# A change to a kernel

A Trainium2 kernel in Tile for eight cores. Each change is traced through the code before it is run; then its result is given, and at the end why.

## The inputs

From the reference program:

~~~python
D_MODEL = 1024
BATCH = 1
SEQ = 1024
DEPTH = 1
PLE_DIM = 256
HEAD_DIM = 64
DIFF_HEADS = 4
DIFF_QK = 2 * HEAD_DIM
DIFF_V = 2 * HEAD_DIM
DIFF_WIDTH = DIFF_HEADS * DIFF_V
DIL_HEADS = 8
DIL_WIDTH = DIL_HEADS * HEAD_DIM
DIL_PATTERNS = ((128, 1), (512, 4), (2048, 16))
MIX_WIDTH = DIFF_WIDTH + DIL_WIDTH
Q_BLOCK = 128
NORM_EPS = 1e-6
MASK_VALUE = -1e30
IN_SPLIT_SIZES = (
    DIFF_HEADS * DIFF_QK,
    DIFF_HEADS * DIFF_QK,
    DIFF_WIDTH,
    DIL_WIDTH,
    DIL_WIDTH,
    DIL_WIDTH,
    MIX_WIDTH,
)
IN_WIDTH = sum(IN_SPLIT_SIZES)
IN_SPLIT_IDX = tuple(int(v) for v in np.cumsum(IN_SPLIT_SIZES)[:-1])
kernel_name = "hymba_diff_dilated_alibi_ple_encoder"
_drawn_inputs = setup_float32
def setup_float32(seed: int = 0) -> dict:
    key = jax.random.key(0)
    ks = jax.random.split(key, 20)
    f32 = jnp.float32
    def gain(k, n):
        return 1.0 + 0.02 * jax.random.normal(k, (DEPTH, n), f32)
    return {
        "x": jax.random.normal(ks[0], (BATCH, SEQ, D_MODEL), f32),
        "p": jax.random.normal(ks[1], (DEPTH, BATCH, SEQ, PLE_DIM), f32),
        "mix_norm_g": gain(ks[2], D_MODEL),
        "w_in": jax.random.normal(ks[3], (DEPTH, D_MODEL, IN_WIDTH), f32) * D_MODEL ** -0.5,
        "diff_q_norm_g": gain(ks[4], HEAD_DIM),
        "diff_k_norm_g": gain(ks[5], HEAD_DIM),
        "lambda_q1": 0.1 * jax.random.normal(ks[6], (DEPTH, HEAD_DIM), f32),
        "lambda_k1": 0.1 * jax.random.normal(ks[7], (DEPTH, HEAD_DIM), f32),
        "lambda_q2": 0.1 * jax.random.normal(ks[8], (DEPTH, HEAD_DIM), f32),
        "lambda_k2": 0.1 * jax.random.normal(ks[9], (DEPTH, HEAD_DIM), f32),
        "diff_sub_norm_g": gain(ks[10], DIFF_V),
        "dil_q_norm_g": gain(ks[11], HEAD_DIM),
        "dil_k_norm_g": gain(ks[12], HEAD_DIM),
        "w_out": jax.random.normal(ks[13], (DEPTH, MIX_WIDTH, D_MODEL), f32) * MIX_WIDTH ** -0.5,
        "ple_norm_g": gain(ks[14], D_MODEL),
        "w_ple_gate": jax.random.normal(ks[15], (DEPTH, D_MODEL, D_MODEL), f32) * D_MODEL ** -0.5,
        "w_ple_proj": jax.random.normal(ks[16], (DEPTH, PLE_DIM, D_MODEL), f32) * PLE_DIM ** -0.5,
    }
def setup_float32(seed=0):
    import zlib
    import numpy as np
    out = dict(_drawn_inputs(seed))
    spreads = {}
    factors = {'mix_norm_g': 4.633,
     'diff_q_norm_g': 8.0,
     'diff_k_norm_g': 8.0,
     'lambda_q1': 7.445,
     'lambda_k2': 8.0,
     'diff_sub_norm_g': 24.464,
     'dil_q_norm_g': 8.0,
     'dil_k_norm_g': 8.0,
     'ple_norm_g': 200.0,
     'p': 3.675,
     'w_ple_gate': 5.254,
     'w_ple_proj': 3.681}
    for name, (base, spread) in spreads.items():
        noise = np.random.default_rng([zlib.crc32(name.encode()), seed]).standard_normal(out[name].shape)
        drawn = base * np.exp(spread * noise) if base else spread * noise
        out[name] = __import__('jax').numpy.asarray(drawn.astype(out[name].dtype))
    for name, factor in factors.items():
        out[name] = (out[name] * factor).astype(out[name].dtype)
    return out
def setup_inputs():
    return {k: jnp.asarray(v).astype(jnp.bfloat16) for k, v in setup_float32(0).items()}
~~~

## The kernel

This version passes the check below. Lines that stand in the diff are not repeated here, as marked.

~~~python
import numpy as np
from concourse import mybir
import concourse.bass as bass
from concourse.libnrt import PhysicalAddress
from concourse.replica_groups import get_dma_mask_from_physical, logical_to_physical_core_id
F32 = mybir.dt.float32
F16 = mybir.dt.float16
BF = mybir.dt.bfloat16
AF = mybir.ActivationFunctionType
ALU = mybir.AluOpType
AX = mybir.AxisListType
G = [list(range(8))]
EPS = 1e-6
NEG = -60000.0
NT = 1056
def input_shard_spec():
    return {"p": (None, None, ("core_a", "core_b", "hbm"), None)}
def _tables():
    p = np.arange(128)[:, None].astype(np.float64)
    tabs = np.zeros((8, 128, NT))
    for c in range(8):
        sd = 2.0 ** (-2.0 * (c // 2 + 1))
        sl = 2.0 ** (-(c + 1.0))
        tabs[c, :, 0:128] = -2 * sd * np.maximum(p - np.arange(128)[None], 0)
        d = p - (np.arange(256)[None] - 64)
        t1 = np.where(np.abs(d) <= 64, -sl * np.abs(d), NEG)
        tabs[c, :, 128:384] = t1
        tabs[c, :, 384:448] = NEG
        tabs[c, :, 448:512] = t1[:, 64:128]
        tabs[c, :, 512:576] = t1[:, 128:192]
        tabs[c, :, 576:640] = NEG
        d = p + 128 - np.arange(384)[None]
        near, same = np.abs(d) <= 64, d % 4 == 0
        tabs[c, :, 640:1024] = np.where(near | same, -sl * 4 * np.abs(d) + np.log(2.0) * (near & same), NEG)
        a = tabs[c, :, 1024:1056].reshape(128, 8, 4)
        pos = np.arange(8)[None] * 128 + p
        a[:, :, 0] = sd * pos
        a[:, :, 1] = 1
        a[:, :, 2] = 1
        a[:, :, 3] = -sd * pos
    return tabs.astype(np.float16)
def kernel(tc, ins, outs):
    nc = tc.nc
    x, w_in, out = ins["x"], ins["w_in"], outs[0]
    ident_d = nc.inline_tensor(np.eye(128, dtype=np.float16), name="ident_c")
    identb_d = nc.inline_tensor(np.eye(128).astype(mybir.dt.np(BF)), name="identb_c")
    tab_d = nc.inline_tensor(_tables(), name="bias_c")
    pid = nc.sync.partition_id()
    pidv = nc.vector.partition_id()
    PEQ = {mybir.EngineType.PE}
    with (
        tc.sbuf_pool(name="cst", bufs=1) as cst,
        tc.sbuf_pool(name="wk", bufs=2) as wk,
        tc.sbuf_pool(name="st", bufs=4) as st,
        tc.psum_pool(name="pb", bufs=2) as pb,
        tc.psum_pool(name="pt", bufs=2) as pt,
        tc.psum_pool(name="pm", bufs=1) as pm,
        tc.psum_pool(name="po", bufs=1) as po,
        tc.tile_pool(name="dr", bufs=1, space=bass.MemoryType.DRAM) as dr,
    ):
        ident = cst.tile([128, 128], F16, name="ident")
        identb = cst.tile([128, 128], BF, name="identb")
        gmix = cst.tile([128, 8], BF, name="gmix")
        gqk = cst.tile([128, 4], BF, name="gqk")
        x_n = cst.tile([128, 8, 1024], BF, name="x_n")
# ... lines 66 to 80 stand in the diff
        for t in range(2, 8):
            nc.sync.dma_start(out=x_n[:, t, :], in_=xv[:, t, :])
            if t == 3:
                nc.sync.dma_start(out=tabs[:], in_=tab_d[bass.ds(pid, 1)].rearrange("o p w -> p (o w)"))
        wz_r = cst.tile([128, 8, 1024], BF, name="wz_r")
        nc.sync.dma_start(out=wz_r[:], in_=wv[:, :, 3072:4096])
        gple = cst.tile([128, 8], BF, name="gple")
        gsub = cst.tile([128, 1], BF, name="gsub")
        lamv = cst.tile([128, 4, 64], BF, name="lamv")
        p_n = cst.tile([128, 256], BF, name="p_n")
        nc.sync.dma_start(out=p_n[:], in_=ins["p"][0, 0])
        nc.sync.dma_start(out=gple[:], in_=ins["ple_norm_g"][0].rearrange("(k p) -> p k", p=128))
        nc.sync.dma_start(out=gsub[:], in_=ins["diff_sub_norm_g"][0].rearrange("(p o) -> p o", o=1))
        for i, n in enumerate(["lambda_q1", "lambda_k1", "lambda_q2", "lambda_k2"]):
            nc.sync.dma_start(out=lamv[:, i, :], in_=ins[n].broadcast_to([128, 64]))
        wg_r = cst.tile([128, 8, 1024], BF, name="wg_r")
        nc.sync.dma_start(out=wg_r[:], in_=ins["w_ple_gate"][0].rearrange("(k p) n -> p k n", p=128))
        wp = cst.tile([128, 2, 1024], BF, name="wp")
        nc.sync.dma_start(out=wp[:], in_=ins["w_ple_proj"][0].rearrange("(k p) n -> p k n", p=128))
        xo = cst.tile([128, 1024], BF, name="xo")
        nc.sync.dma_start(out=xo[:], in_=x[0][bass.ds(pid * 128, 128), :])
        wo = cst.tile([128, 8, 1024], BF, name="wo")
        nc.sync.dma_start(out=wo[:], in_=ins["w_out"][0].rearrange("(k p) n -> p k n", p=128))
        mhalf = cst.tile([128, 8], F32, name="mhalf")
        nc.vector.memset(mhalf[:], -0.5)
        gmf = cst.tile([128, 8], F32, name="gmf")
        nc.vector.tensor_copy(gmf[:], gmix[:])
# ... lines 108 to 136 stand in the diff
        nc.gpsimd.memset(V[:, :, 192:193], 1.0)
        vd = dr.tile([1024, 64], F16, name="vd")
        od = dr.tile([1024, 66], F32, name="od")
        V1 = cst.tile([128, 9, 65], F16, name="V1")
        Vc = cst.tile([128, 2, 4, 65], F16, name="Vc")
        nc.gpsimd.memset(V1[0:64, 0, :], 0.0)
        nc.gpsimd.memset(V1[64:128, 8, :], 0.0)
        nc.gpsimd.memset(V1[:, :, 64:65], 1.0)
        nc.gpsimd.memset(Vc[:, :, :, 64:65], 1.0)
        ssx = cst.tile([128, 8], F32, name="ssx")
        msx = cst.tile([128, 8], F32, name="msx")
        rsx = cst.tile([128, 8], F32, name="rsx")
        epx = cst.tile([128, 8], F32, name="epx")
        def rsq(dst, src, scale, n):
            tmp = st.tile([128, n], F32, name="rsq_t%d" % n)
            nc.gpsimd.tensor_scalar(tmp[:], src, scale, EPS, ALU.mult, ALU.add)
            return nc.gpsimd.tensor_tensor(dst, tmp[:], mhalf[:, 0:n], ALU.pow)
        last = {}
        def tok(t):
            return slice(t * 128, t * 128 + 128)
        def xpose(t):
            pT = pt.tile([128, 8, 128], BF, name="ST")
            for k in range(8):
                nc.tensor.transpose(pT[:, k, :], x_n[:, t, k * 128:(k + 1) * 128], identb[:])
            nc.vector.tensor_tensor(xT[:, :, tok(t)], pT[:], gmf[:].unsqueeze(2).broadcast_to([128, 8, 128]), ALU.mult)
            junk = wk.tile([128, 1024], BF, name="junk")
            nc.scalar.activation(junk[:], x_n[:, t, :], AF.Square, accum_out=ssx[:, t:t + 1])
            nc.vector.tensor_scalar(msx[:, t:t + 1], ssx[:, t:t + 1], 1.0 / 1024, EPS, ALU.mult, ALU.add)
            nc.vector.tensor_scalar(epx[:, t:t + 1], msx[:, t:t + 1], EPS, None, ALU.mult)
            nc.gpsimd.tensor_tensor(rsx[:, t:t + 1], msx[:, t:t + 1], mhalf[:, 0:1], ALU.pow)
        def qk(t):
            u = pb.tile([128, 512], F32, name="S")
            for k in range(8):
                nc.tensor.matmul(u[:, 0:256], xT[:, k, tok(t)], w_r[:, k, 0:256], start=(k == 0), stop=(k == 7))
            uv = u[:, 0:256].rearrange("p (g d) -> p g d", g=4)
            sq = wk.tile([128, 4, 64], F32, name="sq")
            nc.scalar.activation(sq[:], uv, AF.Square)
            s4 = st.tile([128, 4], F32, name="s4")
            nc.vector.tensor_reduce(s4[:], sq[:], AX.X, ALU.add)
            t4 = st.tile([128, 4], F32, name="t4")
            nc.vector.tensor_scalar(t4[:], s4[:], 1.0 / 64, epx[:, t:t + 1], ALU.mult, ALU.add)
            r4 = st.tile([128, 4], F32, name="r4")
            last["pool"] = nc.gpsimd.tensor_tensor(r4[:], t4[:], mhalf[:, 0:4], ALU.pow)
            nc.vector.tensor_tensor(NAT[:, 4 * t:4 * t + 4, 0:64], uv,
                                    r4[:].unsqueeze(2).broadcast_to([128, 4, 64]), ALU.mult)
        def vproj(t):
            u = po.tile([128, 512], F32, name="po")
            for k in range(8):
                nc.tensor.matmul(u[:, 0:192], xT[:, k, tok(t)], w_r[:, k, 256:448], start=(k == 0), stop=(k == 7))
            nc.scalar.mul(V[:, t, 0:192], u[:, 0:192], rsx[:, t:t + 1])
            if t % 4 == 3:
                h = t // 4
                nc.sync.dma_start(out=vd[512 * h:512 * h + 512, :].rearrange("(t p) d -> p t d", p=128),
                                  in_=V[:, 4 * h:4 * h + 4, 0:64])
                nc.sync.dma_start(out=V1[64:128, 4 * h:4 * h + 4, 0:64], in_=V[0:64, 4 * h:4 * h + 4, 0:64])
                nc.sync.dma_start(out=V1[0:64, 4 * h + 1:4 * h + 5, 0:64], in_=V[64:128, 4 * h:4 * h + 4, 0:64])
                nc.sync.dma_start(out=Vc[:, h, :, 0:64],
                                  in_=vd[512 * h:512 * h + 512, :].rearrange("(p c) d -> p c d", c=4))
        def flip(t):
            pq = pm.tile([128, 8, 128], F16, name="pm")
            for g in range(4):
# ... lines 198 to 209 stand in the diff
        O1 = cst.tile([128, 8, 65], F32, name="O1")
        OX = cst.tile([128, 8, 66], F32, name="OX")
        RX = cst.tile([128, 8, 66], F32, name="RX")
        T0 = tabs[:, 0:128]
        T1 = tabs[:, 128:384]
        T23 = tabs[:, 640:1024]
        def t1half(t, b):
            if t == 0 and b == 0:
                return tabs[:, 384:512]
            if t == 7 and b == 1:
                return tabs[:, 512:640]
            return T1[:, 128 * b:128 * b + 128]
        U = [("D", 0), ("D", 1), ("L", 0), ("L", 2), ("L", 4), ("L", 6)] + [("D", t) for t in range(2, 8)]
        Sx, PTx = {}, {}
# ... lines 224 to 230 stand in the diff
            if kind == "D":
                S = pb.tile([128, 1024], F32, name="S")
                kb = 128 * t
                for b0 in (0, 512):
                    l1 = min(max(kb, b0), b0 + 512)
                    dg = b0 <= kb < b0 + 512
                    if l1 > b0:
                        mm(S[:, b0:l1], QD[:, tok(t)], KDm[:, b0:l1], True, l1 == b0 + 512)
                    if l1 < b0 + 512:
                        mm(S[:, l1:b0 + 512], QD[:, tok(t)], KD[:, l1:b0 + 512], l1 == b0, not dg)
                        if dg:
                            mm(S[:, kb:kb + 128], ident[:], T0, False, True)
                nc.vector.tensor_reduce(nmp[:, 0, 96:97], S[:], AX.X, ALU.max, negate=True)
            else:
                S = pb.tile([128, 4, 256], F32, name="S")
                for i in range(2):
                    q = t + i
                    a, b = 2 * i, 2 * i + 1
                    cls, h = q % 4, q // 4
                    if q in (0, 7):
                        mm(S[:, a, 0:128], ident[:], t1half(q, 0), True, False)
                        mm(S[:, a, 128:256], ident[:], t1half(q, 1), False, False)
                    else:
# ... lines 254 to 260 stand in the diff
            nmp = NMPs[n % 3]
            mr = pm.tile([128, 8, 128], F16, name="pm")
            if kind == "D":
                nc.tensor.transpose(mr[:, 0, :], nmp[:, 0, :], ident[:])
                nc.vector.tensor_copy(QD[96:97, tok(t)], mr[96:97, 0, :])
            else:
                for i in range(2):
                    nc.tensor.transpose(mr[:, i, :], nmp[:, i, :], ident[:])
# ... lines 269 to 275 stand in the diff
            PTx[n] = PT
            for i in range(2):
                ST = pt.tile([128, 4, 128], F32, name="ST")
                if kind == "D":
                    for j in range(4):
                        k = 4 * i + j
                        mm(ST[:, j, :], (KDm if k < t else KD)[:, tok(k)], QD[:, tok(t)], j == 0, j == 3 and t != k)
                        if k == t:
                            mm(ST[:, j, :], T0, ident[:], False, j == 3)
                else:
                    q = t + i
                    cls, h = q % 4, q // 4
                    for b in range(2):
                        mm(ST[:, b, :], t1half(q, b), ident[:], b == 0, False)
                        o = 128 * (1 - h) + 128 * b
# ... lines 291 to 297 stand in the diff
            PT = PTx[n]
            O = po.tile([128, 512], F32, name="po")
            if kind == "D":
                for k in range(8):
                    nc.tensor.matmul(O[:, 0:129], PT[:, k, :], V[:, k, 64:193], start=(k == 0), stop=(k == 7))
                r = st.tile([128, 1], F32, name="rl")
                nc.vector.reciprocal(r[:], O[:, 128:129])
                nc.vector.tensor_scalar(send[:, t, :], O[:, 0:128], r[:], None, ALU.mult)
            else:
                for i in range(2):
                    q = t + i
                    cls = q % 4
                    oa, ob_ = O[:, 130 * i:130 * i + 65], O[:, 130 * i + 65:130 * i + 130]
                    mm(oa, PT[:, 4 * i, :], V1[:, q, :], i == 0, False)
                    mm(oa, PT[:, 4 * i + 1, :], V1[:, q + 1, :], False, False)
                    mm(ob_, PT[:, 4 * i + 2, :], Vc[:, 0, cls, :], False, False)
                    mm(ob_, PT[:, 4 * i + 3, :], Vc[:, 1, cls, :], False, i == 1)
                Ov = O[:, 0:260].rearrange("p (i a d) -> p i a d", i=2, a=2)
                nc.vector.tensor_copy(O1[:, t:t + 2, :], Ov[:, :, 0, :])
                nc.scalar.copy(OX[:, t:t + 2, 0:65], Ov[:, :, 1, :])
                if t == 6:
                    nc.vector.tensor_copy(OX[:, :, 65:66], NM[:, :, 1:2])
                    nc.sync.dma_start(out=od[:].rearrange("(h p c) d -> p h c d", h=2, c=4),
                                      in_=OX[:].rearrange("p (h c) d -> p h c d", h=2))
# ... lines 322 to 347 stand in the diff
        xTo = cst.tile([128, 8, 128], F16, name="xTo")
        def own_prep():
            nc.vector.tensor_copy(xTo[:], xT[:, :, bass.ds(pidv * 128, 128)])
            nc.vector.tensor_copy(rown[:, 0:1], rsx[:, bass.ds(pidv, 1)])
            nc.vector.tensor_scalar(rown[:, 1:2], rown[:, 0:1], 0.5, None, ALU.mult)
        def own_z(h):
            hs = slice(h * 512, h * 512 + 512)
            Z = pt.tile([128, 512], F32, name="ST")
            for k in range(8):
# ... lines 357 to 363 stand in the diff
                nc.tensor.transpose(pp_t[:, k, :], p_n[:, k * 128:(k + 1) * 128], identb[:])
            pTs = cst.tile([128, 2, 128], BF, name="pTs")
            nc.scalar.copy(pTs[:], pp_t[:, 0:2, :])
            return pTs
        def own_pp(pTs, h):
            hs = slice(h * 512, h * 512 + 512)
            PP = pt.tile([128, 512], F32, name="ST")
            for k in range(2):
                nc.tensor.matmul(PP[:], pTs[:, k, :], wp[:, k, hs], start=(k == 0), stop=(k == 1))
            nc.scalar.mul(hp[:, hs], PP[:], 0.5)
        recl = cst.tile([128, 8, 64], F16, name="recl")
        with tc.manual_schedule(engines=PEQ):
            for i in range(9):
                if i < 8:
                    xpose(i)
                if i == 0:
                    nc.gpsimd.tensor_tensor(gqc[0:64, :], gqk[0:64, 0:4:2], gqk[0:64, 1:4:2], ALU.mult)
                    nc.gpsimd.tensor_scalar(gqc[0:64, :], gqc[0:64, :], 0.125, None, ALU.mult)
                    a4 = tabs[:, 1024:1056].rearrange("p (t a) -> p t a", a=4)
                    nc.gpsimd.tensor_copy(NAT[:, 0:32:4, 64:66], a4[:, :, 0:2])
                    nc.gpsimd.tensor_copy(NAT[:, 1:32:4, 64:66], a4[:, :, 2:4])
                if 1 <= i <= 8:
                    qk(i - 1)
                    vproj(i - 1)
                if i >= 3:
                    flip(i - 3)
# ... lines 390 to 400 stand in the diff
                if n + 2 < 12:
                    s_nat(n + 2)
                if n + 1 < 12:
                    m_row(n + 1)
                s_tr(n)
                if n >= 1:
                    av(n - 1)
# ... lines 408 to 415 stand in the diff
        ls = cst.tile([128, 2], F32, name="ls")
        le = cst.tile([128, 2], F32, name="le")
        nlam = cst.tile([128, 1], F32, name="nlam")
        with tc.issue_after(last["pool"].ins):
            nc.gpsimd.tensor_scalar(gpf[:], gple[:], 1.0 / 64, None, ALU.mult)
            nc.gpsimd.tensor_scalar(gsc[:], gsub[:], 0.4, None, ALU.mult)
            nc.gpsimd.tensor_tensor(lp[:], lamv[:, 0:4:2, :], lamv[:, 1:4:2, :], ALU.mult)
            nc.vector.tensor_reduce(ls[:], lp[:], AX.X, ALU.add)
            nc.scalar.activation(le[:], ls[:], AF.Exp)
            nc.gpsimd.tensor_tensor(nlam[:], le[:, 1:2], le[:, 0:1], ALU.subtract)
            nc.gpsimd.tensor_scalar(nlam[:], nlam[:], -0.2, None, ALU.add)
        with tc.collective(replica_groups=G, shared_outs=[recl[:]], sems=1) as cc:
            (rs_,) = cc.sems
            inc = cc.remote_dma_broadcast_einops(recl[:], sendl[:], remote_sem=rs_, rearrange="R p S t -> S p R t")
            cc.wait_inc(rs_, inc, acquire=[recl[:]])
        rec = cst.tile([128, 8, 128], F16, name="rec")
        with tc.collective(replica_groups=G, shared_outs=[rec[:]], sems=1) as cc:
# ... lines 433 to 505 stand in the diff
                base = arm.logical - rank
                root = logical_to_physical_core_id(base)
                if rank == 0:
                    cc.wait_entry_barrier(synchronizes=[e[:] for e in ev])
                    total = sum(bin(get_dma_mask_from_physical(logical_to_physical_core_id(base + r), root)).count("1")
                                for r in range(1, 8))
                    for c in range(NCH):
                        cc.wait_inc(cc.sems[c], total, acquire=[ev[c][:]])
                else:
                    to = PhysicalAddress.from_phys(root)
                    for c in range(NCH):
                        cc.remote_dma(ev[c][:, rank, :], obs[c][:], remote_sem=cc.sems[c], pid=to.pnc,
                                      routing_id=to.rid, dma_engine_mask=get_dma_mask_from_physical(me, root))
        with tc.If(pid == 0):
# ... lines 520 to 525 stand in the diff
~~~

## The check

Each version is built for the chip and then run in the instruction-level simulator with its race detector on. The run must end, and the outputs must be finite and agree with the reference within bounds. A version can fail by a data race, a semaphore race, a deadlock, NaN or inf, wrong values, a read of memory that it has not written, or a refusal by the build. The simulator fills memory that was never written with NaN and refuses most reads of bytes that still belong to an earlier tile. Tile gives a tile its slot at its first write; tiles of one tag take their slots in the order in which the code first writes them, while other ready work may be reordered; a deadlock over slots is found when the kernel is built.

## Change 1, to the kernel above

~~~diff
--- before.py
+++ after.py
@@ -66,15 +66,15 @@
         w_r = cst.tile([128, 8, 448], BF, name="w_r")
         xv = x[0].rearrange("(t p) d -> p t d", p=128)
         wv = w_in[0].rearrange("(k p) n -> p k n", p=128)
+        nc.scalar.dma_start(out=x_n[:, 0, :], in_=xv[:, 0, :])
+        nc.scalar.dma_start(out=identb[:], in_=identb_d[:])
         nc.scalar.dma_start(out=gmix[:], in_=ins["mix_norm_g"][0].rearrange("(k p) -> p k", p=128))
-        nc.sync.dma_start(out=x_n[:, 0, :], in_=xv[:, 0, :])
-        nc.scalar.dma_start(out=identb[:], in_=identb_d[:])
         for i, off in enumerate((0, 512, 1536, 2048)):
             nc.sync.dma_start(out=w_r[:, :, i * 64:i * 64 + 64], in_=wv[:, :, bass.ds(pid * 64 + off, 64)])
         nc.scalar.dma_start(out=x_n[:, 1, :], in_=xv[:, 1, :])
-        nc.scalar.dma_start(out=ident[:], in_=ident_d[:])
         nc.sync.dma_start(out=w_r[:, :, 256:320], in_=wv[:, :, bass.ds(pid * 64 + 2560, 64)])
         nc.sync.dma_start(out=w_r[:, :, 320:448], in_=wv[:, :, bass.ds((pid // 2) * 128 + 1024, 128)])
+        nc.scalar.dma_start(out=ident[:], in_=ident_d[:])
         for i, n in enumerate(["diff_q_norm_g", "diff_k_norm_g", "dil_q_norm_g", "dil_k_norm_g"]):
             nc.gpsimd.dma_start(out=gqk[0:64, i:i + 1], in_=ins[n][0].rearrange("(p o) -> p o", o=1))
         tabs = cst.tile([128, NT], F16, name="tabs")
@@ -108,29 +108,25 @@
         sgn = cst.tile([128, 1], F32, name="sgn")
         nc.vector.memset(sgn[:], 1.0)
         nc.vector.memset(sgn[64:96, :], -1.0)
-        k2s = cst.tile([128, 2], F32, name="k2s")
-        nc.vector.memset(k2s[0:64, 0:1], 1.0)
-        nc.vector.memset(k2s[64:128, 0:1], 0.0)
-        nc.vector.memset(k2s[:, 1:2], 0.0)
-        nc.vector.memset(k2s[96:97, 1:2], 1.0)
         gqc = cst.tile([128, 2], F32, name="gqc")
         nc.vector.memset(gqc[64:128, :], 1.0)
         NAT = cst.tile([128, 32, 128], F16, name="NAT")
-        nc.gpsimd.memset(NAT[:, :, 64:128], 0.0)
+        nc.vector.memset(NAT[:, :, 64:128], 0.0)
         nc.gpsimd.memset(NAT[:, 1:32:4, 96:97], 1.0)
-        nc.gpsimd.memset(NAT[:, 3:32:4, 64:65], 1.0)
+        nc.gpsimd.memset(NAT[:, 3:32:4, 64:128:32], 1.0)
         QD = cst.tile([128, 1024], F16, name="QD")
         KD = cst.tile([128, 1024], F16, name="KD")
         KDm = cst.tile([128, 1024], F16, name="KDm")
         QL = cst.tile([128, 1024], F16, name="QL")
         K1 = cst.tile([128, 1152], F16, name="K1")
-        K2 = cst.tile([128, 1024], F16, name="K2")
+        Kc = cst.tile([128, 4, 2, 128], F16, name="Kc")
+        Qc = cst.tile([128, 2, 4, 128], F16, name="Qc")
         nc.gpsimd.memset(K1[:, 0:64], 0.0)
         nc.gpsimd.memset(K1[:, 1088:1152], 0.0)
         NMPs = []
         for i in range(3):
             nmp = cst.tile([128, 2, 128], F16, name="nmp%d" % i)
-            nc.gpsimd.memset(nmp[:], 0.0)
+            nc.vector.memset(nmp[:], 0.0)
             NMPs.append(nmp)
         xT = cst.tile([128, 8, 1024], F16, name="xT")
         V = cst.tile([128, 8, 193], F16, name="V")
@@ -198,12 +194,14 @@
                 nc.tensor.transpose(pq[:, g, :], NAT[:, 4 * t + g, :], ident[:])
             nc.vector.tensor_copy(KD[:, tok(t)], pq[:, 1, :])
             nc.vector.tensor_copy(K1[:, 64 + t * 128:192 + t * 128], pq[:, 3, :])
+            h, j = t // 4, t % 4 * 32
+            nc.vector.tensor_copy(Kc[:, :, h, j:j + 32], pq[:, 3, :].rearrange("q (j c) -> q c j", c=4))
             nc.scalar.mul(QD[:, tok(t)], pq[:, 0, :], gqc[:, 0:1])
             nc.scalar.mul(QL[:, tok(t)], pq[:, 2, :], gqc[:, 1:2])
+            nc.scalar.mul(Qc[:, h, :, j:j + 32], pq[:, 2, :].rearrange("q (j c) -> q c j", c=4), gqc[:, 1:2])
             if t % 4 == 3:
-                hs = slice(512 * (t // 4), 512 * (t // 4) + 512)
+                hs = slice(512 * h, 512 * h + 512)
                 nc.vector.tensor_scalar(KDm[:, hs], KD[:, hs], sgn[:], None, ALU.mult)
-                nc.vector.tensor_scalar(K2[:, hs], K1[:, hs.start + 64:hs.stop + 64], k2s[:, 0:1], k2s[:, 1:2], ALU.mult, ALU.add)
         send = cst.tile([128, 8, 128], F16, name="send")
         sendl = cst.tile([128, 8, 64], F16, name="sendl")
         NM = cst.tile([128, 8, 2], F32, name="NM")
@@ -224,7 +222,7 @@
         def mm(o, l, r, start, stop):
             nc.tensor.matmul(o, l, r, start=start, stop=stop, skip_group_check=True)
         def qcls(t):
-            return QL[:, 512 * (t // 4) + t % 4:512 * (t // 4) + 512:4]
+            return Qc[:, t // 4, t % 4, :]
         def s_nat(n):
             kind, t = U[n]
             nmp = NMPs[n % 3]
@@ -254,7 +252,7 @@
                         mm(S[:, a, :], ident[:], T1, True, False)
                     mm(S[:, b, :], ident[:], T23[:, 128 * (1 - h):128 * (1 - h) + 256], False, False)
                     mm(S[:, a, :], QL[:, tok(q)], K1[:, 128 * q:128 * q + 256], False, False)
-                    mm(S[:, b, :], qcls(q), K2[:, cls:1024:4], False, True)
+                    mm(S[:, b, :], qcls(q), Kc[:, cls, :, :].rearrange("q h j -> q (h j)"), False, True)
                 nc.vector.tensor_reduce(nmp[:, :, 64:128:32], S[:].rearrange("p (i a) k -> p i a k", i=2), AX.X, ALU.max, negate=True)
         def m_row(n):
             kind, t = U[n]
@@ -269,7 +267,7 @@
                 nc.vector.tensor_copy(NM[:, t:t + 2, :], nmp[:, :, 64:128:32])
                 h, c = t // 4, t % 4
                 nc.vector.tensor_copy(QL[64:65, 128 * t:128 * t + 256].rearrange("o (i p) -> o i p", i=2), mr[64:65, 0:2, :])
-                nc.scalar.copy(QL[96:97, 512 * h:512 * h + 512].rearrange("o (p c) -> o c p", c=4)[:, c:c + 2, :], mr[96:97, 0:2, :])
+                nc.scalar.copy(Qc[96:97, h, c:c + 2, :], mr[96:97, 0:2, :])
         def s_tr(n):
             kind, t = U[n]
             PT = wk.tile([128, 8, 128], F16, name="PT")
@@ -291,7 +289,7 @@
                         mm(ST[:, 2 + b, :], T23[:, o:o + 128], ident[:], False, False)
                     for b in range(2):
                         mm(ST[:, b, :], K1[:, 128 * q + 128 * b:128 * q + 128 * b + 128], QL[:, tok(q)], False, False)
-                        mm(ST[:, 2 + b, :], K2[:, cls + 512 * b:512 * b + 512:4], qcls(q), False, b == 1)
+                        mm(ST[:, 2 + b, :], Kc[:, cls, b, :], qcls(q), False, b == 1)
                 nc.scalar.activation(PT[:, 4 * i:4 * i + 4, :], ST[:], AF.Exp)
         def av(n):
             kind, t = U[n]
@@ -322,26 +320,26 @@
                     nc.sync.dma_start(out=RX[:], in_=od[:].rearrange("(t p) d -> p t d", p=128))
         def merge():
             mm_ = st.tile([128, 8], F32, name="mm_")
-            nc.vector.tensor_tensor(mm_[:], NM[:, :, 0], RX[:, :, 65], ALU.min)
+            nc.gpsimd.tensor_tensor(mm_[:], NM[:, :, 0], RX[:, :, 65], ALU.min)
             da = st.tile([128, 2, 8], F32, name="da")
-            nc.vector.tensor_tensor(da[:, 0, :], mm_[:], NM[:, :, 0], ALU.subtract)
-            nc.vector.tensor_tensor(da[:, 1, :], mm_[:], RX[:, :, 65], ALU.subtract)
+            nc.gpsimd.tensor_tensor(da[:, 0, :], mm_[:], NM[:, :, 0], ALU.subtract)
+            nc.gpsimd.tensor_tensor(da[:, 1, :], mm_[:], RX[:, :, 65], ALU.subtract)
             ea = st.tile([128, 2, 8], F32, name="ea")
             nc.scalar.activation(ea[:], da[:], AF.Exp)
             dl = st.tile([128, 2, 8], F32, name="dl")
-            nc.vector.tensor_tensor(dl[:, 0, :], ea[:, 0, :], O1[:, :, 64], ALU.mult)
-            nc.vector.tensor_tensor(dl[:, 1, :], ea[:, 1, :], RX[:, :, 64], ALU.mult)
+            nc.gpsimd.tensor_tensor(dl[:, 0, :], ea[:, 0, :], O1[:, :, 64], ALU.mult)
+            nc.gpsimd.tensor_tensor(dl[:, 1, :], ea[:, 1, :], RX[:, :, 64], ALU.mult)
             de = st.tile([128, 8], F32, name="de")
-            nc.vector.tensor_tensor(de[:], dl[:, 0, :], dl[:, 1, :], ALU.add)
+            nc.gpsimd.tensor_tensor(de[:], dl[:, 0, :], dl[:, 1, :], ALU.add)
             rd = st.tile([128, 8], F32, name="rd")
             nc.vector.reciprocal(rd[:], de[:])
             cc_ = st.tile([128, 2, 8], F32, name="cc_")
-            nc.vector.tensor_tensor(cc_[:], ea[:], rd[:].unsqueeze(1).broadcast_to([128, 2, 8]), ALU.mult)
+            nc.gpsimd.tensor_tensor(cc_[:], ea[:], rd[:].unsqueeze(1).broadcast_to([128, 2, 8]), ALU.mult)
             t1 = wk.tile([128, 8, 64], F32, name="t1", bufs=1)
-            nc.vector.tensor_tensor(t1[:], O1[:, :, 0:64], cc_[:, 0, :].unsqueeze(2).broadcast_to([128, 8, 64]), ALU.mult)
+            nc.gpsimd.tensor_tensor(t1[:], O1[:, :, 0:64], cc_[:, 0, :].unsqueeze(2).broadcast_to([128, 8, 64]), ALU.mult)
             t2 = wk.tile([128, 8, 64], F32, name="t2", bufs=1)
-            nc.vector.tensor_tensor(t2[:], RX[:, :, 0:64], cc_[:, 1, :].unsqueeze(2).broadcast_to([128, 8, 64]), ALU.mult)
-            nc.vector.tensor_tensor(sendl[:], t1[:], t2[:], ALU.add)
+            nc.gpsimd.tensor_tensor(t2[:], RX[:, :, 0:64], cc_[:, 1, :].unsqueeze(2).broadcast_to([128, 8, 64]), ALU.mult)
+            nc.gpsimd.tensor_tensor(sendl[:], t1[:], t2[:], ALU.add)
         sz = cst.tile([128, 1024], F16, name="sz")
         hp = cst.tile([128, 1024], F32, name="hp")
         rown = cst.tile([128, 2], F32, name="rown")
@@ -357,7 +355,8 @@
                 nc.tensor.matmul(Z[:], xTo[:, k, :], wz_r[:, k, hs], start=(k == 0), stop=(k == 7))
             th = wk.tile([128, 512], F32, name="th")
             nc.scalar.activation(th[:], Z[:], AF.Tanh, scale=rown[:, 1:2])
-            nc.vector.scalar_tensor_tensor(sz[:, hs], th[:], 1.0, Z[:], ALU.add, ALU.mult)
+            nc.vector.tensor_scalar(th[:], th[:], 1.0, rown[:, 0:1], ALU.add, ALU.mult)
+            nc.vector.tensor_tensor(sz[:, hs], th[:], Z[:], ALU.mult)
         def own_p():
             pp_t = pm.tile([128, 8, 128], BF, name="pm")
             for k in range(2):
@@ -390,11 +389,11 @@
                 if i == 7:
                     own_prep()
             flip(6)
-            own_z(0)
+            own_z(1)
             flip(7)
-            own_z(1)
             s_nat(0)
             s_nat(1)
+            own_z(0)
             pTs = own_p()
             m_row(0)
             for n in range(12):
@@ -408,8 +407,6 @@
                 if n == 8:
                     merge()
             av(11)
-            for h in range(2):
-                own_pp(pTs, h)
         gpf = cst.tile([128, 8], F32, name="gpf")
         gsc = cst.tile([128, 1], F32, name="gsc")
         lp = cst.tile([128, 2, 64], F32, name="lp")
@@ -433,73 +430,98 @@
             (rs_,) = cc.sems
             inc = cc.remote_dma_broadcast_einops(rec[:], send[:], remote_sem=rs_, rearrange="R p S t -> S p R t")
             cc.wait_inc(rs_, inc, acquire=[rec[:]])
-        y = cst.tile([128, 1024], F16, name="y")
-        yT = cst.tile([128, 8, 128], F16, name="yT")
-        nc.vector.scalar_tensor_tensor(y[:, 512:1024].rearrange("p (h d) -> p h d", h=8), recl[:], rown[:, 0:1],
-                                       sz[:, 512:1024].rearrange("p (h d) -> p h d", h=8), ALU.mult, ALU.mult)
-        ypb = pm.tile([128, 8, 128], F16, name="pm")
-        for k in (4, 5, 6, 7):
-            nc.tensor.transpose(ypb[:, k, :], y[:, k * 128:(k + 1) * 128], ident[:])
-        nc.scalar.mul(yT[:, 4:8, :], ypb[:, 4:8, :], 0.5)
-        X2 = pb.tile([128, 1024], F32, name="S")
-        for h in range(2):
-            hs = slice(h * 512, h * 512 + 512)
-            for i, k in enumerate((4, 5, 6, 7)):
-                nc.tensor.matmul(X2[:, hs], yT[:, k, :], wo[:, k, hs], start=(i == 0), stop=False)
-        ad = cst.tile([128, 4, 128], F32, name="ad")
-        nc.vector.scalar_tensor_tensor(ad[:], rec[:, 1:8:2, :], nlam[:], rec[:, 0:8:2, :], ALU.mult, ALU.add)
-        sa = st.tile([128, 4], F32, name="sa")
-        aj = wk.tile([128, 4, 128], F32, name="aj", bufs=1)
-        for h in range(4):
-            nc.scalar.activation(aj[:, h, :], ad[:, h, :], AF.Square, accum_out=sa[:, h:h + 1])
-        ra = st.tile([128, 4], F32, name="ra")
-        rsq(ra[:], sa[:], 1.0 / 128, 4)
-        ra2 = st.tile([128, 4], F32, name="ra2")
-        nc.gpsimd.tensor_scalar(ra2[:], ra[:], rown[:, 0:1], None, ALU.mult)
-        for h in range(4):
-            nc.vector.scalar_tensor_tensor(y[:, h * 128:(h + 1) * 128], ad[:, h, :], ra2[:, h:h + 1],
-                                           sz[:, h * 128:(h + 1) * 128], ALU.mult, ALU.mult)
-        ypa = pm.tile([128, 8, 128], F16, name="pm")
-        for k in range(4):
-            nc.tensor.transpose(ypa[:, k, :], y[:, k * 128:(k + 1) * 128], ident[:])
-        nc.vector.tensor_scalar(yT[:, 0:4, :], ypa[:, 0:4, :], gsc[:], None, ALU.mult)
-        x2 = cst.tile([128, 1024], F16, name="x2")
-        s2 = st.tile([128, 2], F32, name="s2")
-        xj = wk.tile([128, 1024], BF, name="junk")
-        x2T = cst.tile([128, 8, 128], F16, name="x2T")
-        for h in range(2):
-            hs = slice(h * 512, h * 512 + 512)
-            for i, k in enumerate((0, 1, 2, 3)):
-                nc.tensor.matmul(X2[:, hs], yT[:, k, :], wo[:, k, hs], start=False, stop=(i == 3))
-            nc.vector.tensor_tensor(x2[:, hs], X2[:, hs], xo[:, hs], ALU.add)
-            nc.scalar.activation(xj[:, hs], x2[:, hs], AF.Square, accum_out=s2[:, h:h + 1])
-            xp = pt.tile([128, 8, 128], F16, name="ST")
+        with tc.manual_schedule(engines=PEQ):
+            for h in range(2):
+                own_pp(pTs, h)
+            y = cst.tile([128, 1024], F16, name="y")
+            yT = cst.tile([128, 8, 128], F16, name="yT")
+            nc.vector.tensor_tensor(y[:, 512:1024].rearrange("p (h d) -> p h d", h=8), recl[:],
+                                    sz[:, 512:1024].rearrange("p (h d) -> p h d", h=8), ALU.mult)
+            ypb = pm.tile([128, 8, 128], F16, name="pm")
+            for k in (4, 5, 6, 7):
+                nc.tensor.transpose(ypb[:, k, :], y[:, k * 128:(k + 1) * 128], ident[:])
+            nc.scalar.mul(yT[:, 4:8, :], ypb[:, 4:8, :], 0.5)
+            XA = pb.tile([128, 1024], F32, name="S")
+            XB = pb.tile([128, 1024], F32, name="S")
+            X2 = [XA[:, 0:256], XA[:, 512:768], XB[:, 0:256], XB[:, 512:768]]
+            CS = [slice(256 * c, 256 * c + 256) for c in range(4)]
+            for c in range(4):
+                nc.tensor.matmul(X2[c], identb[:], xo[:, CS[c]], start=True, stop=False)
+                for k in (4, 5, 6, 7):
+                    nc.tensor.matmul(X2[c], yT[:, k, :], wo[:, k, CS[c]], start=False, stop=False)
+            ad = cst.tile([128, 4, 128], F32, name="ad")
+            sa = st.tile([128, 4], F32, name="sa")
+            aj = wk.tile([128, 4, 128], F32, name="aj", bufs=1)
+            for i in (2, 0):
+                nc.vector.scalar_tensor_tensor(ad[:, i:i + 2, :], rec[:, 2 * i + 1:2 * i + 4:2, :], nlam[:],
+                                               rec[:, 2 * i:2 * i + 4:2, :], ALU.mult, ALU.add)
+            for h in (2, 3):
+                nc.scalar.activation(aj[:, h, :], ad[:, h, :], AF.Square, accum_out=sa[:, h:h + 1])
+            for h in (0, 1):
+                nc.vector.scalar_tensor_tensor(aj[:, h, :], ad[:, h, :], 1.0, ad[:, h, :], ALU.mult, ALU.mult,
+                                               accum_out=sa[:, h:h + 1])
+            sb = st.tile([128, 4], F32, name="sb")
+            nc.vector.tensor_scalar(sb[:], sa[:], 1.0 / 128, EPS, ALU.mult, ALU.add)
+            ra = st.tile([128, 4], F32, name="ra")
+            nc.gpsimd.tensor_tensor(ra[:], sb[:], mhalf[:, 0:4], ALU.pow)
+            ya = cst.tile([128, 512], F32, name="ya")
+            nc.vector.tensor_tensor(ya[:], ad[:].rearrange("p h d -> p (h d)"), sz[:, 0:512], ALU.mult)
+            for h in range(4):
+                nc.vector.tensor_scalar(y[:, h * 128:(h + 1) * 128], ya[:, h * 128:(h + 1) * 128], ra[:, h:h + 1], None, ALU.mult)
+            yp0 = pm.tile([128, 8, 128], F16, name="pm")
+            yp1 = po.tile([128, 8, 128], F16, name="po")
             for k in range(4):
-                nc.tensor.transpose(xp[:, k, :], x2[:, h * 512 + k * 128:h * 512 + (k + 1) * 128], ident[:])
-            nc.vector.tensor_tensor(x2T[:, 4 * h:4 * h + 4, :], xp[:, 0:4, :],
-                                    gpf[:, 4 * h:4 * h + 4].unsqueeze(2).broadcast_to([128, 4, 128]), ALU.mult)
-        s2s = st.tile([128, 1], F32, name="s2s")
-        nc.gpsimd.tensor_tensor(s2s[:], s2[:, 0:1], s2[:, 1:2], ALU.add)
-        r2 = st.tile([128, 1], F32, name="r2")
-        rsq(r2[:], s2s[:], 1.0 / 1024, 1)
-        r2s = st.tile([128, 1], F32, name="r2s")
-        nc.gpsimd.tensor_scalar(r2s[:], r2[:], 32.0, None, ALU.mult)
-        NCH = 4
-        W = 1024 // NCH
-        ev = [cst.tile([128, 8, W], BF, name="ev%d" % c, tag="wz_r%d" % c) for c in range(NCH)]
-        obs = []
-        for c in range(NCH):
-            cs = slice(c * W, c * W + W)
-            Gt = pt.tile([128, 512], F32, name="ST")
-            for k in range(8):
-                nc.tensor.matmul(Gt[:, 0:W], x2T[:, k, :], wg_r[:, k, cs], start=(k == 0), stop=(k == 7))
-            tg = wk.tile([128, W], F32, name="tg")
-            nc.scalar.activation(tg[:], Gt[:, 0:W], AF.Tanh, scale=r2s[:])
-            og = wk.tile([128, W], F32, name="og")
-            nc.vector.scalar_tensor_tensor(og[:], tg[:], 1.0, hp[:, cs], ALU.add, ALU.mult)
-            ob = cst.tile([128, W], BF, name="ob%d" % c)
-            nc.vector.tensor_tensor(ob[:], og[:], x2[:, cs], ALU.add)
-            obs.append(ob)
+                nc.tensor.transpose((yp0 if k < 2 else yp1)[:, k, :], y[:, k * 128:(k + 1) * 128], ident[:])
+            nc.vector.tensor_scalar(yT[:, 0:2, :], yp0[:, 0:2, :], gsc[:], None, ALU.mult)
+            nc.scalar.mul(yT[:, 2:4, :], yp1[:, 2:4, :], gsc[:])
+            x2 = cst.tile([128, 1024], F16, name="x2")
+            s2 = st.tile([128, 4], F32, name="s2")
+            xj = wk.tile([128, 1024], BF, name="junk")
+            x2T = cst.tile([128, 8, 128], F16, name="x2T")
+            def x2_mm(c):
+                for k in range(4):
+                    nc.tensor.matmul(X2[c], yT[:, k, :], wo[:, k, CS[c]], start=False, stop=(k == 3))
+                if c % 2 == 0:
+                    nc.vector.tensor_copy(x2[:, CS[c]], X2[c])
+                else:
+                    nc.scalar.copy(x2[:, CS[c]], X2[c])
+                nc.scalar.activation(xj[:, CS[c]], x2[:, CS[c]], AF.Square, accum_out=s2[:, c:c + 1])
+            def x2_tr(c):
+                xp = pt.tile([128, 8, 128], F16, name="ST")
+                for k in range(2):
+                    nc.tensor.transpose(xp[:, k, :], x2[:, c * 256 + k * 128:c * 256 + (k + 1) * 128], ident[:])
+                nc.vector.tensor_tensor(x2T[:, 2 * c:2 * c + 2, :], xp[:, 0:2, :],
+                                        gpf[:, 2 * c:2 * c + 2].unsqueeze(2).broadcast_to([128, 2, 128]), ALU.mult)
+            x2_mm(0)
+            x2_mm(1)
+            x2_tr(0)
+            x2_mm(2)
+            x2_tr(1)
+            x2_mm(3)
+            x2_tr(2)
+            x2_tr(3)
+            s2s = st.tile([128, 1], F32, name="s2s")
+            nc.vector.tensor_reduce(s2s[:], s2[:], AX.X, ALU.add)
+            s2t = st.tile([128, 1], F32, name="s2t")
+            nc.vector.tensor_scalar(s2t[:], s2s[:], 1.0 / 1024 / 1024, EPS / 1024, ALU.mult, ALU.add)
+            r2s = st.tile([128, 1], F32, name="r2s")
+            nc.gpsimd.tensor_tensor(r2s[:], s2t[:], mhalf[:, 0:1], ALU.pow)
+            NCH = 4
+            W = 1024 // NCH
+            ev = [cst.tile([128, 8, W], BF, name="ev%d" % c, tag="wz_r%d" % c) for c in range(NCH)]
+            obs = []
+            for c in range(NCH):
+                cs = slice(c * W, c * W + W)
+                Gt = pt.tile([128, 512], F32, name="ST")
+                for k in range(8):
+                    nc.tensor.matmul(Gt[:, 0:W], x2T[:, k, :], wg_r[:, k, cs], start=(k == 0), stop=(k == 7))
+                tg = wk.tile([128, W], F32, name="tg")
+                nc.scalar.activation(tg[:], Gt[:, 0:W], AF.Tanh, scale=r2s[:])
+                og = wk.tile([128, W], F32, name="og")
+                nc.vector.scalar_tensor_tensor(og[:], tg[:], 1.0, hp[:, cs], ALU.add, ALU.mult)
+                ob = cst.tile([128, W], BF, name="ob%d" % c)
+                nc.vector.tensor_tensor(ob[:], og[:], x2[:, cs], ALU.add)
+                obs.append(ob)
         with tc.collective(replica_groups=G, shared_outs=[e[:] for e in ev], sems=NCH, alternate_barrier_sems=True) as cc:
             for arm in tc.SwitchCoreId(engines=[mybir.EngineType.Pool], n=128):
                 me, rank = int(arm) % 128, arm.logical % 8
@@ -520,6 +542,4 @@
             for c in range(NCH):
                 cs = slice(c * W, c * W + W)
                 nc.sync.dma_start(out=out[0][0:128, cs], in_=obs[c][:])
-            for c in range(NCH):
-                cs = slice(c * W, c * W + W)
                 nc.sync.dma_start(out=out[0][128:1024, cs].rearrange("(r p) f -> p r f", p=128), in_=ev[c][:, 1:8, :])
~~~

### Trace

1. Hunks in order.
   - Loads: `x_n[:, 0, :]` moves to the ACT queue, and `identb`, `gmix` and `ident` change place.
   - Constants: `k2s` and `K2` go. `Kc [128,4,2,128]` and `Qc [128,2,4,128]` arrive. The `NAT` and `nmp` memsets move to VectorE, and the ones in group 3 now sit in columns 64 and 96.
   - `flip`: fills `Kc` and `Qc` from `pq` (tag `pm`). `qcls`, `s_nat`, `m_row` and `s_tr` read and write them.
   - `merge`: its elementwise work moves to GpSimd.
   - `own_z`: folds `rown` into `sz`.
   - Main schedule: `own_z(1)` now precedes `own_z(0)`, and `own_pp` moves after the collectives.
   - Tail: under PE manual scheduling. `X2` becomes four quarters in two `S` tiles, `xo` is added by matmul, `yp1` takes tag `po`, and the norms are rewritten.
   - Output: two loops become one.

2. Loads. Each DMA still fills the same tile before its readers are traced, so Tile's tracked dependencies order them across queues. `w_r`, `ident` and `identb` keep sources and shapes. This hunk closes.

3. Index map of the new copies. For t=0, h=0 and j=0; for t=5, h=1 and j=32; for t=7, h=1 and j=96. `pq[:, 3, :].rearrange("q (j c) -> q c j", c=4)` is [128,4,32], and so are `Kc[:, :, h, j:j + 32]` and `Qc[:, h, :, j:j + 32]`. Token 128t+4a+c lands at half h, class c, place 32(t%4)+a. The old slice `cls + 512*b : 512*b+512 : 4` put token 512b+4p+cls at place p. With p = 32(t%4)+a these agree: token 5·128+4·3+2 = 654 gives p = (654-512-2)/4 = 35 = 32+3. All eight `flip` calls fill 32 places each, so 8·32·4 = 1024 columns are written before a read.

4. Operand shapes. `Kc[:, cls, :, :]` flattened is a contiguous 256 columns, half 0 then half 1, the order of `K2[:, cls:1024:4]`. `Kc[:, cls, b, :]` and `Qc[:, t // 4, t % 4, :]` are 128 wide. All of them start at partition 0.

5. Do the augmented rows still cancel, now that `K1` carries a one in row 96 too? `NAT[:, 3:32:4, 64:128:32]` selects columns 64 and 96. In group 2, columns 64 to 127 are zero, so `QL` and `Qc` start with zero there (`gqc[64:128]` is 1). `m_row` writes `QL[64:65, ...]` and `Qc[96:97, h, c:c + 2, :]` only. K1·QL therefore adds row 64's maximum plus 1·0, and Kc·Qc adds 0·1 plus row 96's maximum. The removed `k2s` masking did the same job. For t=6, h=1 and c=2, so classes 2 and 3 are written; `mr[96:97, 0:2, :]` is [1,2,128], equal to the destination. The suspicion of a double offset closes.

6. Can a maximum enter `s_nat` early? Unit n's `m_row` writes its own pair of classes in its own half, and its `s_nat` comes before it. The pairs of L units 0, 2, 4 and 6 are disjoint. In `nmp`, a D unit reads only row 96, so a stale column 64 does no harm; an L unit rewrites both columns.

7. Memset order: VectorE clears `NAT`, GpSimd then writes ones, and later `a4` writes columns 64:66 of groups 0 and 1. They overlap within one tile, so Tile orders them as traced. The strided read of F16 PSUM by VectorE and ScalarE is legal: the Trainium skill's PSUM page allows any dtype on reads at element alignment. Both engines read the `pm` bank, and Tile serializes accesses to one bank within one tensor.

8. `merge` on GpSimd. `NM`, `RX`, `O1`, `ea`, `rd`, `t1` and `t2` are all SBUF tiles, so the ban on GpSimd touching PSUM is not met. Reads after writes between Pool instructions work on each partition's own data, with Tile's waits besides. `reciprocal` stays on VectorE and `Exp` on ScalarE. `sendl` is complete before the collective sends it. `issue_after(last["pool"].ins)` points at the `qk(7)` instruction, earlier than `merge`, so no cycle forms.

9. `own_z`: `th` becomes (tanh+1)·rown, then times `Z`. `rown` is written by `own_prep` at i=7, before `own_z(1)`. The tensor_tensor has one PSUM input, as required. The removed `ra2` and the `rown` factor of `y[:, 512:1024]` match this fold. The factors 0.5 for the dilated part and `gsc` for the differential part remain.

10. PSUM space: `S` takes 2 slots of 2 banks, `ST` 2, `pm` 1 and `po` 1, which is 8. `XA` and `XB` take both `S` slots after the last `s_nat` tiles are reduced. `X2` quarters start at columns 0 and 512, so each has a bank to itself; its `start=True` clears no other open group. The identity matmul is `start=True`, the k=4..7 matmuls and later k=0..3 accumulate, and k=3 stops. Transposes in between go to `pm`, `po` and `ST`.

11. PE order for a cycle: `own_pp` twice (`ST`), `ypb`, the partial sums, then `yp0`, which needs `ypb` read by `nc.scalar.mul(yT[:, 4:8, :] ...)`. That read depends only on earlier PE work. `yp1` needs `po` after `av(11)`, which is earlier. `x2_mm(2)` and `x2_tr(1)` and so on wait on copies of earlier matmuls; two `ST` slots drain through VectorE. No later PE instruction feeds an earlier one.

12. Tail arithmetic. i=2 reads rec 5,7 and 4,6; i=0 reads 1,3 and 0,2, so all four `ad` heads are written. `sa` columns 2,3 come from ScalarE and 0,1 from VectorE. The `accum_out` on `scalar_tensor_tensor` is new; the Trainium skill does not say how this builder reduces it, and a sum is needed. `yp0[:, 0:2]` and `yp1[:, 2:4]` are exactly what was transposed. `x2` already includes `xo`, so dropping the add is right. `r2s` = (s/1024² + EPS/1024)^-0.5 = 32·(s/1024+EPS)^-0.5, the old value. `x2T[:, 2 * c:2 * c + 2]` covers all eight for c=0..3.

13. Space, rounded to 32 bytes: five 16384 tiles and the four `ev` tiles of 4096 make 98304. `NAT` and four Q/K tiles add 16384, `wp` and `hp` 8192, thirteen 2048 tiles and the four `ob` tiles of 512 together 28672, `sendl` and `recl` 2048. `w_r`, `tabs`, `K1` and the three `nmp` tiles add 13120. `V`, `V1`, `Vc`, `O1`, `OX` and `RX` add 11648. The identities, `lamv`, `p_n`, `pTs` and `lp` add 2560, and small tiles 640. The constants total 181568. `wk` is 18432 + 6144, and `st` is 704·4 = 2816. The sum is 208960 against about 208 KiB (the SBUF page's usable figure), leaving about 3,900 bytes. It fits.

14. Output: merging the loops keeps every region; `ev` is acquired in the collective above.

15. Weighing: no certain fault was met. The riskiest new access is the extra one in row 96 of `K1` against `QL`, closed by the zero columns of `NAT` group 2. The `accum_out` form and the margin of about 3,900 bytes keep some doubt. The forecast is a pass.

Verdict before the run: it passes the check (chance of passing: 83 in 100).

### Result

The version was refused by the build.

~~~text
AssertionError: tensor_tensor on nc.gpsimd: min with in0 dt.float32, in1 dt.float32 and out dt.float32 has no Pool-engine datapath: with a floating-point out the Pool engine runs only pow, or add, subtract and mult on floating-point inputs (neuron-cc: NCC_IBIR766 "the Pool engine only supports pow/add/subtract/mult for float TensorTensor", or NCC_IXCG966 / NCC_IXCG083 when in0 is a 32- or 64-bit integer); use nc.vector.tensor_tensor
~~~

## Trying a fix

The build refuses a `min` in `nc.gpsimd.tensor_tensor` with float32 inputs and output: for a floating-point output the Pool engine runs only pow, add, subtract and mult. The only printed Pool call with `ALU.min` is the first one of `merge`, `nc.gpsimd.tensor_tensor(mm_[:], NM[:, :, 0], RX[:, :, 65], ALU.min)`, where `mm_`, `NM` and `RX` are all F32. The change set it off by moving the elementwise work of `merge` from VectorE to GpSimd. Step 8 looked at memory and ordering, not at the operation. The other eight moved calls use subtract, mult or add, and the printed Pool calls with `ALU.pow` are on the allowed list. A repair can supply the same minimum on an engine that has it. VectorE does, as before the change, and the message names `nc.vector.tensor_tensor`. Only that line moves back; the rest of `merge` stays on GpSimd.

~~~diff
--- before.py
+++ after.py
@@ -321,5 +321,5 @@
         def merge():
             mm_ = st.tile([128, 8], F32, name="mm_")
-            nc.gpsimd.tensor_tensor(mm_[:], NM[:, :, 0], RX[:, :, 65], ALU.min)
+            nc.vector.tensor_tensor(mm_[:], NM[:, :, 0], RX[:, :, 65], ALU.min)
             da = st.tile([128, 2, 8], F32, name="da")
             nc.gpsimd.tensor_tensor(da[:, 0, :], mm_[:], NM[:, :, 0], ALU.subtract)
~~~

The minimum ran on VectorE in the passing version, with the same operands, so this refusal is closed. `mm_` now crosses from VectorE to GpSimd, an order that Tile supplies; no tile or byte is added. The build stopped at this line, so the tail has not been built yet: `accum_out` on `scalar_tensor_tensor`, the margin of about 3,900 bytes and the PE order under manual scheduling could hide a second fault. A pass is still more likely. Chance of passing: 77 in 100.

The patched version passed the check.

The run confirms that this line was the only one the check objected to; the patched version was not run on a chip. The patch cures the fault for the check and gives up only the move of one small minimum. "The other eight moved calls" is wrong: the change moved ten `merge` calls, so nine others stay on GpSimd. No other printed place needs mending, and no run tested the tail's hunks alone.

## Why change 1 failed

The rule that decides the case comes from the build's message: what the Pool engine accepts depends on the operation and on whether the output is floating-point, not only on where the operands lie. Before the change the minimum stood on `nc.vector`, which the rule does not touch, and the floating-point two-tensor work printed on GpSimd was subtract, mult, add or pow.

On a chip. The build refuses this version, so no program exists and nothing reaches a chip.

The trace in hindsight. Step 8 went wrong. It cleared the whole `merge` hunk with "the ban on GpSimd touching PSUM is not met" and a remark on partitions, so the operations themselves were never tested. Listing the `ALU` argument of each moved line would have shown subtract, mult and add throughout, with `min` as the one exception. Every GpSimd `tensor_tensor` printed from the kernel before the change uses `ALU.mult`, `ALU.pow`, `ALU.subtract` or `ALU.add`, while `ALU.min` stood only on `nc.vector`. That pattern was a cue, though not a proof; the rule itself came with the build's message.

Step 15, "no certain fault was met", inherits the gap. Its two doubts, the `accum_out` form and the space margin, were not the fault: the patched version keeps both and passes.

To carry over. To carry over: when elementwise work moves from `nc.vector` to `nc.gpsimd`, check each instruction's ALU op as well as its memory: by the build's message a Pool `tensor_tensor` with a floating-point output takes only pow, or add, subtract and mult on floating-point inputs, so a `tensor_tensor` `min` with a floating-point output cannot move there.
